# A change to a kernel

A Trainium2 kernel in Tile for eight cores. Each change is traced through the code before it is run; then its result is given, and at the end why.

## The inputs

From the reference program:

~~~python
D_MODEL = 1024
BATCH = 1
SEQ = 1024
DEPTH = 1
RET_HEADS = 4
RET_DK = 256
RET_DV = 512
RET_CHUNK = 128
RET_QK_W = RET_HEADS * RET_DK
RET_V_W = RET_HEADS * RET_DV
ATT_GROUPS = ((128, 1), (512, 4), (2048, 16))
N_ATT_GROUPS = len(ATT_GROUPS)
ATT_HEADS_PER_GROUP = 4
ATT_HEAD_DIM = 128
ATT_GROUP_W = ATT_HEADS_PER_GROUP * ATT_HEAD_DIM
N_ATT_HEADS = N_ATT_GROUPS * ATT_HEADS_PER_GROUP
REL_BUCKETS = 32
REL_MAX_DIST = 2048
D_FF = 4 * D_MODEL
N_BRANCHES = 2
RMS_EPS = 1e-6
GN_EPS = 1e-5
ROPE_BASE = 10000.0
IN_SIZES = ([RET_QK_W, RET_QK_W, RET_V_W, RET_V_W]
            + [ATT_GROUP_W] * (3 * N_ATT_GROUPS)
            + [D_MODEL] * N_BRANCHES)
IN_COLS = sum(IN_SIZES)
IN_OFFSETS = [sum(IN_SIZES[:i + 1]) for i in range(len(IN_SIZES) - 1)]
kernel_name = "hybrid_retention_dilated_attn_block"
_drawn_inputs = setup_float32
def setup_float32(seed: int = 0) -> dict:
    key = jax.random.key(0)
    ks = jax.random.split(key, 18)
    nrm = jax.random.normal
    f32 = jnp.float32
    return {
        "x": nrm(ks[0], (BATCH, SEQ, D_MODEL), f32),
        "c": nrm(ks[1], (BATCH, D_MODEL), f32),
        "w_ada": nrm(ks[2], (DEPTH, D_MODEL, 6 * D_MODEL), f32) * D_MODEL ** -0.5,
        "b_ada": nrm(ks[3], (DEPTH, 6 * D_MODEL), f32) * 0.02,
        "norm1_g": 1.0 + 0.02 * nrm(ks[4], (DEPTH, D_MODEL), f32),
        "w_in": nrm(ks[5], (DEPTH, D_MODEL, IN_COLS), f32) * D_MODEL ** -0.5,
        "rel_bias": nrm(ks[6], (REL_BUCKETS, N_ATT_HEADS), f32) * 0.5,
        "ret_gn_g": 1.0 + 0.02 * nrm(ks[7], (DEPTH, RET_V_W), f32),
        "ret_gn_b": 0.02 * nrm(ks[8], (DEPTH, RET_V_W), f32),
        "w_ret_out": nrm(ks[9], (DEPTH, RET_V_W, D_MODEL), f32) * RET_V_W ** -0.5,
        "w_att_out": nrm(ks[10], (DEPTH, ATT_GROUP_W, D_MODEL), f32) * ATT_GROUP_W ** -0.5,
        "w_o": nrm(ks[11], (DEPTH, D_MODEL, D_MODEL), f32) * D_MODEL ** -0.5,
        "norm2_g": 1.0 + 0.02 * nrm(ks[12], (DEPTH, D_MODEL), f32),
        "w_ff1": nrm(ks[13], (DEPTH, D_MODEL, D_FF), f32) * D_MODEL ** -0.5,
        "w_ff2": nrm(ks[14], (DEPTH, D_FF, D_MODEL), f32) * D_FF ** -0.5,
        "norm_f_g": 1.0 + 0.02 * nrm(ks[15], (D_MODEL,), f32),
    }
def setup_float32(seed=0):
    import zlib
    import numpy as np
    out = dict(_drawn_inputs(seed))
    spreads = {}
    factors = {'norm1_g': 5.291,
     'ret_gn_g': 21.418,
     'ret_gn_b': 21.525,
     'norm2_g': 13.749,
     'norm_f_g': 21.063,
     'rel_bias': 14.762}
    for name, (base, spread) in spreads.items():
        noise = np.random.default_rng([zlib.crc32(name.encode()), seed]).standard_normal(out[name].shape)
        drawn = base * np.exp(spread * noise) if base else spread * noise
        out[name] = __import__('jax').numpy.asarray(drawn.astype(out[name].dtype))
    for name, factor in factors.items():
        out[name] = (out[name] * factor).astype(out[name].dtype)
    return out
def setup_inputs():
    return {k: jnp.asarray(v).astype(jnp.bfloat16) for k, v in setup_float32(0).items()}
~~~

## The kernel

This version passes the check below.

~~~python
import contextlib
import math
import numpy as np
import ml_dtypes
from concourse import mybir, bass
from concourse.libnrt import PhysicalAddress, get_dma_mask_from_physical, logical_to_physical_core_id
BF = mybir.dt.bfloat16
F32 = mybir.dt.float32
AF = mybir.ActivationFunctionType
ALU = mybir.AluOpType
AX = mybir.AxisListType
G8 = [list(range(8))]
NEG = -1e30
POOL = mybir.EngineType.Pool
MANUAL = True
def input_shard_spec():
    return {
        "w_ff1": (None, None, "hbm"),
        "w_ff2": (None, "hbm", None),
    }
def _bucket(dist):
    d = np.maximum(dist, 1).astype(np.float32)
    large = 16 + (np.log(d / np.float32(16)) / np.float32(math.log(2048 / 16)) * np.float32(16)).astype(np.int32)
    large = np.minimum(large, 31)
    return np.where(dist < 16, dist, large)
R1N, R2N = 1152, 384
def _consts():
    bf = ml_dtypes.bfloat16
    oh = np.zeros((33, R1N + 2 * R2N), np.float32)
    def fill(col, bucket_dist, valid):
        if valid:
            oh[int(_bucket(np.array([bucket_dist]))[0]), col] = 1.0
        else:
            oh[32, col] = NEG
    for y in range(R1N):
        m = 639 - y
        fill(y, m, 0 <= m <= 128)
    for y in range(R2N):
        m = 255 - y
        fill(R1N + y, m * 4, 0 <= m <= 128)
        fill(R1N + R2N + y, (m // 4) * 16, m >= 0 and m % 4 == 0 and m // 4 <= 128)
    ident = np.eye(128, dtype=np.float32)
    J = ident[::-1]
    caus = (np.arange(128)[None, :] >= np.arange(128)[:, None]).astype(np.float32)
    cst = np.concatenate([ident, J, caus, np.ones((128, 128), np.float32)], axis=1)
    rot = np.zeros((8, 128, 4, 512), np.float32)
    flag = np.zeros((8, 128, 1), np.float32)
    hm = np.zeros((8, 128, 1), np.float32)
    inv = 10000.0 ** (-np.arange(128, dtype=np.float64) / 128)
    i = np.arange(512, dtype=np.float64)
    for r in range(8):
        p, h = r % 2, r // 2
        lg = np.log1p(-(2.0 ** (-5.0 - h)))
        ang = (np.float32(1) * (p * 512 + i).astype(np.float32))[None, :] * inv.astype(np.float32)[:, None]
        c, s = np.cos(ang.astype(np.float64)), np.sin(ang.astype(np.float64))
        qd, kd = np.exp(lg * (i - 256)), np.exp(lg * (256 - i)) / 16.0
        rot[r, :, 0], rot[r, :, 1] = c * qd, s * qd
        rot[r, :, 2], rot[r, :, 3] = c * kd, s * kd
        flag[r] = math.exp(lg * 512) if p else 0.0
        hm[r] = 0.0 if p else NEG
    return oh.astype(bf), cst.astype(bf), rot.astype(bf), np.concatenate([flag, hm], axis=2)
def _target(arm, tr):
    lg = int(arm.logical)
    ph = logical_to_physical_core_id(lg - lg % 8 + tr, arm.node_id_4, trn_type="TRN2")
    return PhysicalAddress.from_phys(ph), get_dma_mask_from_physical(arm.pa.phys, ph)
def _mask0(r):
    ph = [logical_to_physical_core_id(i, 0, trn_type="TRN2") for i in (r, 0)]
    return get_dma_mask_from_physical(*ph)
def kernel(tc, ins, outs):
    nc = tc.nc
    PE, DV, AC, GP, SY = nc.tensor, nc.vector, nc.scalar, nc.gpsimd, nc.sync
    pid = nc.partition_id()
    p_ = pid % 2
    h_ = pid // 2
    x = ins["x"][0]
    w_in = ins["w_in"][0].rearrange("(k p) c -> p k c", p=128)
    w_ada = ins["w_ada"][0].rearrange("(k p) c -> p k c", p=128)
    oh_d, cst_d, rot_d, fh_d = [nc.inline_tensor(a, name=n) for a, n in zip(_consts(), ["c_oh", "c_cst", "c_rot", "c_fh"])]
    rscr = nc.dram_tensor("rscr", (1, R1N + 2 * R2N), BF)
    with contextlib.ExitStack() as es:
        P = es.enter_context(tc.sbuf_pool(name="keep", bufs=1))
        pmm = es.enter_context(tc.psum_pool(name="pmm", bufs=5))
        ph1 = contextlib.ExitStack()
        psx_cm = contextlib.ExitStack()
        psx = psx_cm.enter_context(tc.psum_pool(name="psx", bufs=1))
        sb = ph1.enter_context(tc.sbuf_pool(name="ph1", bufs=1))
        if MANUAL:
            es.enter_context(tc.manual_schedule())
        def mm():
            return pmm.tile([128, 512], F32, name="mm", tag="mm")
        def tr(n=512):
            return pmm.tile([128, n], BF, name="tr", tag="mm")
        hist = []
        def load(out, in_, depth=4):
            i = SY.dma_start(out=out, in_=in_)
            i = getattr(i, "ins", i)
            if len(hist) >= depth:
                tc.add_manual_dep(i, hist[len(hist) - depth].name, mybir.DependencyInfo(mybir.DependencyClass.Sync, mybir.DependencyReason.DATA), reason="queue depth")
            hist.append(i)
        wt = P.tile([128, 512], BF, name="wt")
        DV.memset(wt[:], 0.25)
        def keep_warm(n, cols=512):
            m = psx.tile([128, 1536], F32, name="S", tag="S")
            for _ in range(n):
                PE.matmul(m[:, 0:cols], wt[:, 0:128], wt[:, 0:cols], start=True, stop=True)
        keep_warm(3)
        crow = sb.tile([1, 1024], BF, name="crow")
        AC.dma_start(out=crow[:], in_=ins["c"][:, :])
        xh = sb.tile([128, 4, 1024], BF, name="xh", tag="xh")
        wad1 = sb.tile([128, 8, 256], BF, name="wad1", tag="wad1")
        def load_x(b, n):
            SY.dma_start(out=xh[:, b:b + n, :], in_=x[bass.ds(p_ * 512 + b * 128, n * 128), :].rearrange("(b p) c -> p b c", p=128))
        load_x(0, 2)
        SY.dma_start(out=wad1[:], in_=w_ada[:, :, bass.ds(pid * 256, 256)])
        load_x(2, 1)
        load_x(3, 1)
        cst = P.tile([128, 512], BF, name="cst")
        vrow = sb.tile([56, 128], BF, name="vrow")
        AC.dma_start(out=cst[:, 0:128], in_=cst_d[:, 0:128])
        AC.dma_start(out=vrow[0:48, :], in_=ins["b_ada"][0].rearrange("(k p) -> k p", p=128))
        AC.dma_start(out=vrow[48:56, :], in_=ins["norm1_g"][0].rearrange("(k p) -> k p", p=128))
        ident, J, caus, ones = cst[:, 0:128], cst[:, 128:256], cst[:, 256:384], cst[:, 384:512]
        vrow2 = sb.tile([24, 128], BF, name="vrow2")
        fh = P.tile([128, 2], F32, name="fh")
        flag, hm = fh[:, 0:1], fh[:, 1:2]
        oh = sb.tile([33, R1N + 2 * R2N], BF, name="oh", tag="oh")
        rb = sb.tile([33, 3], BF, name="rb")
        DV.memset(rb[:], 1.0)
        def small_loads(n):
            if n == 0:
                SY.dma_start(out=oh[:], in_=oh_d[:, :])
                SY.dma_start(out=cst[:, 128:512], in_=cst_d[:, 128:512])
                SY.dma_start(out=rb[0:32, :].unsqueeze(2), in_=ins["rel_bias"].rearrange("b (g h) -> b g h", g=3)[:, :, bass.ds(h_, 1)])
                return
            SY.dma_start(out=fh[:], in_=fh_d[bass.ds(pid, 1)].rearrange("o p a -> (o p) a"))
            for r0, ap, n in ((0, ins["norm2_g"][0], 8), (8, ins["ret_gn_g"][0, bass.ds(h_ * 512, 512)], 4),
                              (12, ins["ret_gn_b"][0, bass.ds(h_ * 512, 512)], 4), (16, ins["norm_f_g"][:], 8)):
                SY.dma_start(out=vrow2[r0:r0 + n, :], in_=ap.rearrange("(k p) -> k p", p=128))
        mhalf = P.tile([128, 2], F32, name="mhalf")
        DV.memset(mhalf[:], -0.5)
        one1 = P.tile([1, 1], BF, name="one1")
        DV.memset(one1[:], 1.0)
        warm = P.tile([128, 1], F32, name="warm")
        AC.activation(warm[:], mhalf[:, 0:1], AF.Tanh)
        watt = P.tile([128, 8, 9, 128], BF, name="watt", tag="RA")
        wret = P.tile([128, 8, 1536], BF, name="wret", tag="RB")
        ATT0 = 6144
        order = [(1, 1), (2, 1), (0, 1), (1, 2), (2, 2), (0, 2), (0, 0), (1, 0), (2, 0)]
        slot = {gp: n for n, gp in enumerate(order)}
        def load_att(gp):
            g, part = gp
            load(watt[:, :, slot[gp], :], w_in[:, :, bass.ds(h_ * 128 + (ATT0 + (3 * g + part) * 512), 128)])
        cps = mm()
        for k in range(8):
            PE.matmul(cps[:, k:k + 1], crow[:, k * 128:(k + 1) * 128], one1[:], start=True, stop=True)
        th = sb.tile([128, 8], F32, name="th")
        AC.activation(th[:], cps[:, 0:8], AF.Tanh, scale=0.5)
        sc = P.tile([128, 8], BF, name="sc")
        sqt = [P.tile([128, 1024], BF, name="sq%d" % i) for i in range(2)]
        ssx = sb.tile([128, 5], F32, name="ssx")
        rsx = sb.tile([128, 4], F32, name="rsx")
        def x_sq(b, eng, cs=slice(0, 1024), col=None):
            col = b if col is None else col
            acc = ssx[:, col:col + 1]
            if eng == "a":
                AC.activation(sqt[0][:, cs], xh[:, b, cs], AF.Square, scale=1.0 / 32, accum_out=acc)
            else:
                DV.tensor_tensor_reduce(sqt[1][:, cs], xh[:, b, cs], xh[:, b, cs], 1.0 / 1024, 1e-6, ALU.mult, ALU.add, acc)
        x_sq(1, "v")
        DV.scalar_tensor_tensor(sc[:], th[:], 1.0, cps[:, 0:8], ALU.add, ALU.mult)
        keep_warm(9)
        vc = P.tile([128, 56], F32, name="vc")
        vc2 = P.tile([128, 24], F32, name="vc2")
        def modulation_mm(w, ntile, name):
            m = mm()
            for j in range(ntile):
                for k in range(8):
                    PE.matmul(m[:, j:j + 1], w[:, k, j * 128:(j + 1) * 128], sc[:, k:k + 1], start=(k == 0), stop=(k == 7))
            mine = P.tile([128, ntile], F32, name="modmine" + name)
            def out():
                i = DV.tensor_scalar(mine[:], m[:, 0:ntile], 0.5, None, ALU.mult)
                return getattr(i, "ins", i)
            return mine, out
        def modulation_gather(mine, dst, stream):
            with tc.collective(replica_groups=G8, shared_outs=[dst], sems=1, stream=stream) as cc:
                inc = cc.remote_dma_broadcast_einops(dst, mine[:], remote_sem=cc.sems[0], repeat="R p f -> S p R f")
                cc.wait_inc(cc.sems[0], inc, acquire=[dst])
        def x_rs(b0, b1, eps):
            if eps is not None:
                GP.tensor_scalar(ssx[:, eps:eps + 1], ssx[:, eps:eps + 1], 1e-6, None, ALU.add)
            GP.tensor_tensor(rsx[:, b0:b1], ssx[:, b0:b1], mhalf[:, 0:b1 - b0], ALU.pow)
        def x_scale(b):
            DV.tensor_scalar(xh[:, b, :], xh[:, b, :], rsx[:, b:b + 1], None, ALU.mult)
        def x_scale_half(b):
            AC.mul(xh[:, b, 512:1024], xh[:, b, 512:1024], rsx[:, b:b + 1])
            DV.tensor_scalar(xh[:, b, 0:512], xh[:, b, 0:512], rsx[:, b:b + 1], None, ALU.mult)
        hT = sb.tile([128, 8, 512], BF, name="hT")
        m1b = P.tile([128, 16], F32, name="m1b")
        A1 = P.tile([128, 8], F32, name="A1")
        B1 = m1b
        def affine(eng, out, in_, a, b):
            if eng == "v":
                DV.tensor_scalar(out, in_, a, b, ALU.mult, ALU.add)
            else:
                AC.activation(out, in_, AF.Identity, scale=a, bias=b)
        korder = tuple(range(8))
        kslot = [{0: (0, 0), 2: (0, 1), 4: (0, 2), 1: (1, 0), 3: (1, 1), 5: (1, 2), 6: (2, 0), 7: (2, 1)},
                 {k: (k % 2, k // 2) for k in range(8)}]
        def x_T_tiles(i):
            return [pmm.tile([128, n, 256], BF, name="tx", tag="mm") for n in ((3, 3, 2), (4, 4))[i]]
        def x_T(i, b, ts):
            for k in korder:
                t, n = kslot[i][k]
                PE.transpose(ts[t][:, n, b * 128:(b + 1) * 128], xh[:, 2 * i + b, k * 128:(k + 1) * 128], ident)
        def x_affine(i, ts, ks=korder):
            for k in ks:
                t, n = kslot[i][k]
                affine("vav"[t], hT[:, k, i * 256:(i + 1) * 256], ts[t][:, n, :], A1[:, k:k + 1], B1[:, k:k + 1])
        def k_half(g, i, m, hook={}):
            for n, k in enumerate(korder):
                if k in hook:
                    hook[k]()
                PE.matmul(m[:, i * 256:(i + 1) * 256], watt[:, k, slot[(g, 1)], :], hT[:, k, i * 256:(i + 1) * 256], start=(n == 0), stop=(n == 7))
        mod1 = P.tile([128, 8, 2], F32, name="mod1")
        load(watt[:, 0:4, 0, :], w_in[:, 0:4, bass.ds(h_ * 128 + (ATT0 + 2048), 128)])
        with tc.collective(replica_groups=G8, shared_outs=[mod1[:]], sems=1, stream="m1") as cc:
            x_sq(0, "a")
            x_rs(0, 2, 0)
            mine, gate = modulation_mm(wad1, 2, "m1")
            hist += [gate()] * 4
            inc = cc.remote_dma_broadcast_einops(mod1[:], mine[:], remote_sem=cc.sems[0], repeat="R p f -> S p R f")
            keep_warm(1)
            x_scale(0)
            vps = tr(56)
            PE.transpose(vps[:], vrow[:], ident[0:56, 0:56])
            DV.tensor_copy(vc[:], vps[:])
            x_scale(1)
            x_sq(2, "a")
            x_sq(3, "a", slice(0, 512))
            x_sq(3, "v", slice(512, 1024), 4)
            x_rs(2, 3, 2)
            GP.tensor_tensor(ssx[:, 3:4], ssx[:, 3:4], ssx[:, 4:5], ALU.add)
            x_rs(3, 4, None)
            ts0 = x_T_tiles(0)
            x_T(0, 0, ts0)
            x_T(0, 1, ts0)
            cc.wait_inc(cc.sems[0], inc, acquire=[mod1[:]])
        load(watt[:, 4:8, 0, :], w_in[:, 4:8, bass.ds(h_ * 128 + (ATT0 + 2048), 128)])
        load_att(order[1])
        DV.tensor_tensor(m1b[:], mod1[:].rearrange("p r f -> p (r f)"), vc[:, 0:16], ALU.add)
        DV.scalar_tensor_tensor(A1[:], m1b[:, 8:16], 1.0, vc[:, 48:56], ALU.add, ALU.mult)
        x_affine(0, ts0, (0, 1))
        x_scale(2)
        ts1 = x_T_tiles(1)
        x_affine(0, ts0, (2, 3, 4, 5, 6))
        x_scale_half(3)
        x_affine(0, ts0, (7,))
        mk = [psx.tile([128, 1536], F32, name="S", tag="S")]
        k_half(1, 0, mk[0], {2: lambda: x_T(1, 0, ts1), 7: lambda: x_T(1, 1, ts1)})
        x_affine(1, ts1)
        mk.append(mm())
        k_half(2, 0, mk[1])
        for gp in order[2:5]:
            load_att(gp)
        small_loads(0)
        load_att(order[5])
        small_loads(1)
        for gp in order[6:9]:
            load_att(gp)
        xo = P.tile([128, 1024], BF, name="xo")
        for q in range(2):
            load(xo[64 * q:64 * q + 64, :], x[bass.ds(pid * 64 + 512 * q, 64), :])
        load(wret[:, :, 256:512], w_in[:, :, bass.ds(h_ * 256 + 1024, 256)])
        rot = sb.tile([128, 4, 512], BF, name="rot")
        load(rot[:], rot_d[bass.ds(pid, 1)].rearrange("o p a b -> (o p) a b"))
        def bias_rows():
            nch = (R1N + 2 * R2N) // 128
            rps = mm()
            for c in range(nch):
                g = 0 if c < R1N // 128 else 1 + (c - R1N // 128) // (R2N // 128)
                PE.matmul(rps[:, c:c + 1], oh[:, c * 128:(c + 1) * 128], rb[:, g:g + 1], start=True, stop=True)
            rcol = sb.tile([128, nch], BF, name="rcol")
            DV.tensor_copy(rcol[:], rps[:, 0:nch])
            def turn():
                t = tr(128)
                PE.transpose(t[0:nch, :], rcol[:], ident)
                rrow = sb.tile([nch, 128], BF, name="rrow")
                DV.tensor_copy(rrow[:], t[0:nch, :])
                SY.dma_start(out=rscr[:, :].rearrange("o (c p) -> (o c) p", p=128), in_=rrow[:])
            return turn
        M1 = sb.tile([128, 4, 640], BF, name="M1")
        M23 = sb.tile([128, 2, 256], BF, name="M23")
        rs = rscr[:, :]
        def overlap(off, pstep, n):
            return bass.AP(tensor=rs.tensor, offset=off, ap=[[pstep, 128], [1, n]])
        def bias_tiles():
            for g in range(2):
                SY.dma_start(out=M23[:, g, :], in_=overlap(R1N + g * R2N, 1, 256))
            for r in range(4):
                SY.dma_start(out=M1[:, r, :], in_=overlap(3 - r, 4, 640))
            DV.tensor_scalar(M1[:, :, 0:128], M1[:, :, 0:128], hm, None, ALU.add)
            DV.tensor_scalar(M23[:, :, 0:128], M23[:, :, 0:128], hm, None, ALU.add)
        def proj_T(w, hh, n=512):
            m = mm()
            for k in range(8):
                PE.matmul(m[:, 0:n], w(k), hh[:, k, :], start=(k == 0), stop=(k == 7))
            return m
        evn = [0]
        def evac(out, in_, scale=None, eng=None):
            evn[0] += 1
            if eng is None:
                eng = "v" if evn[0] % 2 else "a"
            if eng == "v":
                if scale is None:
                    DV.tensor_copy(out, in_)
                else:
                    DV.tensor_scalar(out, in_, scale, None, ALU.mult)
            else:
                if scale is None:
                    AC.copy(out, in_)
                else:
                    AC.mul(out, in_, scale)
        kvsend = sb.tile([128, 2304], BF, name="kvsend")
        kvrecv = sb.tile([128, 2304], BF, name="kvrecv")
        k1own = sb.tile([128, 512], BF, name="k1own")
        v1own = sb.tile([128, 4, 128], BF, name="v1own")
        for j, (g, dst) in enumerate(((1, kvsend[:, 0:512]), (2, kvsend[:, 512:1024]), (0, k1own[:]))):
            if j < 2:
                k_half(g, 1, mk[j])
            else:
                mk.append(mm())
                for n, k in enumerate(korder):
                    PE.matmul(mk[2][:], watt[:, k, slot[(g, 1)], :], hT[:, k, :], start=(n == 0), stop=(n == 7))
            evac(dst, mk[j][:, 0:512], eng="vav"[j])
        evac(kvsend[:, 2048:2176], k1own[:, 384:512])
        hTv = hT[:].rearrange("p k (l r) -> p k r l", r=4)
        for r in range(4):
            m = mm()
            for k in range(8):
                PE.matmul(m[:, 0:256], hTv[:, k, r, :], watt[:, k, 3:5, :].rearrange("p a b -> p (a b)"), start=(k == 0), stop=(k == 7))
            evac(kvsend[:, 1024 + r * 256:1024 + (r + 1) * 256], m[:, 0:256])
            if r == 1:
                turn = bias_rows()
                t = tr(24)
                PE.transpose(t[:], vrow2[:], ident[0:24, 0:24])
                DV.tensor_copy(vc2[:], t[:])
            if r == 2:
                turn()
        for b in (3, 0, 1, 2):
            m = mm()
            for k in range(8):
                PE.matmul(m[:, 0:128], hT[:, k, b * 128:(b + 1) * 128], watt[:, k, 5, :], start=(k == 0), stop=(k == 7))
            evac(v1own[:, b, :], m[:, 0:128])
            if b == 3:
                evac(kvsend[:, 2176:2304], v1own[:, 3, :])
        def exchange(dst, src, stream):
            with tc.collective(replica_groups=G8, shared_outs=[dst], sems=1, stream=stream) as cc:
                for arm in tc.SwitchCoreId([POOL], n=256):
                    pa, mask = _target(arm, (int(arm.logical) % 8) ^ 1)
                    cc.remote_dma(dst, src, remote_sem=cc.sems[0], pid=pa.pnc, routing_id=pa.rid, dma_engine_mask=mask)
                    cc.wait_inc(cc.sems[0], bin(mask).count("1"), acquire=[dst])
        exchange(kvrecv[:], kvsend[:], "kv")
        for n in range(2):
            load(wret[:, :, 512 + 256 * n:768 + 256 * n], w_in[:, :, bass.ds(h_ * 512 + 2048 + 256 * n, 256)])
            if n == 0:
                bias_tiles()
                load(wret[:, :, 0:256], w_in[:, :, bass.ds(h_ * 256, 256)])
        for n in range(2):
            load(wret[:, :, 1024 + 256 * n:1280 + 256 * n], w_in[:, :, bass.ds(h_ * 512 + 4096 + 256 * n, 256)])
        wad2 = sb.tile([128, 8, 512], BF, name="wad2", tag="xh")
        for n in range(2):
            load(wad2[:, :, 256 * n:256 * n + 256], w_ada[:, :, bass.ds(pid * 512 + 2048 + 256 * n, 256)])
        wg = P.tile([128, 8, 2048], BF, name="wg", tag="R1")
        for n in range(8):
            load(wg[:, :, n * 256:(n + 1) * 256], w_in[:, :, 10752 + n * 256:10752 + (n + 1) * 256])
        wao = P.tile([128, 4, 1024], BF, name="wao")
        for n in range(2):
            load(wao[:, :, 512 * n:512 * n + 512], ins["w_att_out"][0].rearrange("(k p) c -> p k c", p=128)[:, :, 512 * n:512 * n + 512])
        aq = sb.tile([128, 3, 512], BF, name="aq")
        for g in range(3):
            m = proj_T(lambda k, g=g: watt[:, k, slot[(g, 0)], :], hT)
            evac(aq[:, g, :], m[:, ::-1], 128 ** -0.5)
        ysend = sb.tile([128, 8, 5, 64], BF, name="ysend")
        yrecv = P.tile([128, 8, 5, 64], BF, name="yrecv")
        ySa = ysend[:, :, 4, :].rearrange("p s (l r) -> p s l r", r=4)
        es_, dens, pTs = {}, {}, {}
        def att_scores(r):
            S = psx.tile([128, 1536], F32, name="S", tag="S")
            q = [aq[:, g, :].rearrange("p (l r) -> p r l", r=4)[:, 3 - r, :] for g in range(3)]
            def kk(buf, g):
                return buf[:, (g - 1) * 512:g * 512].rearrange("p (l r) -> p r l", r=4)[:, r, :]
            PE.matmul(S[:, 0:128], q[0], kvrecv[:, 2048:2176], start=True, stop=True)
            PE.matmul(S[:, 128:512], q[0], k1own[:, 0:384], start=True, stop=True)
            PE.matmul(S[:, 512:640], q[0], k1own[:, 384:512], start=True, stop=True)
            PE.matmul(S[:, 640:768], q[1], kk(kvrecv, 1), start=True, stop=True)
            PE.matmul(S[:, 768:896], q[1], kk(kvsend, 1), start=True, stop=True)
            PE.matmul(S[:, 896:1024], q[2], kk(kvrecv, 2), start=True, stop=True)
            PE.matmul(S[:, 1024:1152], q[2], kk(kvsend, 2), start=True, stop=True)
            nm = sb.tile([128, 2], F32, name="nm", tag="nm", bufs=2)
            DV.tensor_tensor_reduce(S[:, 0:640], S[:, 0:640], M1[:, r, :], -1.0, 3e38, ALU.add, ALU.min, nm[:, 0:1])
            DV.tensor_tensor_reduce(S[:, 640:1152], S[:, 640:1152], M23[:].rearrange("p a b -> p (a b)"), -1.0, nm[:, 0:1], ALU.add, ALU.min, nm[:, 1:2])
            e = sb.tile([128, 1152], BF, name="e", tag="e", bufs=2)
            den = sb.tile([128, 1], F32, name="den", tag="den", bufs=2)
            AC.activation(e[:], S[:, 0:1152], AF.Exp, scale=-1.0, bias=nm[:, 1:2], accum_out=den[:])
            es_[r], dens[r] = e, den
        band = ((0, 32), (0, 64), (32, 96), (64, 128), (96, 128))
        boff = (0, 32, 96, 160, 224)
        def att_norm(r):
            e, den = es_[r], dens[r]
            DV.reciprocal(den[:], den[:])
            DV.tensor_scalar(e[:], e[:], den[:], None, ALU.mult)
        def att_T(r):
            e = es_[r]
            pT = sb.tile([128, 768], BF, name="pT", tag="pT", bufs=2)
            t = tr(512)
            for c in range(4):
                PE.transpose(t[:, c * 128:(c + 1) * 128], e[:, 640 + c * 128:768 + c * 128], J)
            evac(pT[:, 0:512], t[:], eng="v")
            t = tr(256)
            for c, (l0, l1) in enumerate(band):
                PE.matmul(t[:, boff[c]:boff[c] + l1 - l0], e[:, c * 128:(c + 1) * 128], J[:, l0:l1], is_transpose=True)
            evac(pT[:, 512:768], t[:], eng="a")
            pTs[r] = pT
        def att_AV(r):
            o, pT = mm(), pTs[r]
            for c in range(4):
                b_, g = (kvrecv, kvsend)[c % 2], c // 2
                v = b_[:, 1024 + r * 256 + g * 128:1024 + r * 256 + (g + 1) * 128]
                PE.matmul(o[:, 0:128], v, pT[:, c * 128:(c + 1) * 128], start=(c == 0), stop=False)
            for c, (l0, l1) in enumerate(band):
                v = v1own[:, c - 1, :] if c else kvrecv[:, 2176:2304]
                PE.matmul(o[:, l0:l1], v, pT[:, 512 + boff[c]:512 + boff[c] + l1 - l0], start=False, stop=(c == 4))
            DV.tensor_copy(ySa[:, :, :, r], o[:, 0:128].rearrange("p (s l) -> p s l", s=8))
        def rotary_mm(w0):
            a = []
            for t in range(2):
                m = proj_T(lambda k, t=t: wret[:, k, w0 + t * 128:w0 + (t + 1) * 128], hT)
                s = sb.tile([128, 512], BF, name="rt", tag="rt", bufs=4)
                AC.copy(s[:], m[:])
                a.append(s)
            return a
        def rotary_mul(a, out, ci, o):
            c, s = rot[:, ci, :], rot[:, ci + 1, :]
            u, v, op = ((c, s, ALU.subtract), (s, c, ALU.add))[o]
            t1 = sb.tile([128, 512], BF, name="rt1", tag="rt1", bufs=2)
            t2 = sb.tile([128, 512], BF, name="rt2", tag="rt2", bufs=2)
            DV.tensor_tensor(t1[:], a[0][:], u, ALU.mult)
            DV.tensor_tensor(t2[:], a[1][:], v, ALU.mult)
            DV.tensor_tensor(out[:, o, :], t1[:], t2[:], op)
        rkT = sb.tile([128, 2, 512], BF, name="rkT")
        rqT = sb.tile([128, 2, 512], BF, name="rqT")
        rv = sb.tile([128, 4, 512], BF, name="rv")
        rkn = sb.tile([128, 4, 256], BF, name="rkn")
        stsend = sb.tile([128, 2, 512], BF, name="stsend")
        strecv = sb.tile([128, 2, 512], BF, name="strecv")
        st0 = sb.tile([128, 2, 512], BF, name="st0")
        sgg = sb.tile([128, 4, 512], BF, name="sgg", tag="oh")
        sgb = sb.tile([128, 4, 512], BF, name="sgb", tag="wad1")
        def ret_v(b):
            m = mm()
            for k in range(8):
                PE.matmul(m[:], hT[:, k, b * 128:(b + 1) * 128], wret[:, k, 512:1024], start=(k == 0), stop=(k == 7))
            evac(rv[:, b, :], m[:])
        def ret_kT():
            for b2 in range(2):
                t = tr(512)
                for b in (2 * b2, 2 * b2 + 1):
                    for d in range(2):
                        PE.transpose(t[:, (b % 2) * 256 + d * 128:(b % 2) * 256 + (d + 1) * 128], rkT[:, d, b * 128:(b + 1) * 128], ident)
                evac(rkn[:, 2 * b2:2 * b2 + 2, :].rearrange("p a b -> p (a b)"), t[:])
        def ret_state():
            for d in range(2):
                m = mm()
                for b in range(4):
                    PE.matmul(m[:], rkn[:, b, d * 128:(d + 1) * 128], rv[:, b, :], start=(b == 0), stop=(b == 3))
                evac(stsend[:, d, :], m[:])
        gt = {}
        def ret_g_tanh(t4):
            m = gm0[t4] = proj_T(lambda k: wret[:, k, 1024 + t4 * 128:1024 + (t4 + 1) * 128], hT)
            gt[t4] = sb.tile([128, 512], BF, name="tt", tag="tt", bufs=2)
            def act():
                AC.activation(gt[t4][:], m[:], AF.Tanh, scale=0.5)
            return act
        def ret_g_post(t4):
            sg = sb.tile([128, 512], BF, name="sg", tag="sg", bufs=2)
            DV.scalar_tensor_tensor(sg[:], gt[t4][:], 1.0, gm0[t4][:], ALU.add, ALU.mult)
            DV.tensor_scalar(sgg[:, t4, :], sg[:], gnh[:, t4:t4 + 1], None, ALU.mult)
            DV.tensor_scalar(sgb[:, t4, :], sg[:], gnh[:, 4 + t4:5 + t4], None, ALU.mult)
        gm0 = {}
        sT = {}
        def ret_scores(jb):
            m = mm()
            n = 512 - 128 * jb
            for d in range(2):
                PE.matmul(m[:, 0:n], rkT[:, d, jb * 128:(jb + 1) * 128], rqT[:, d, jb * 128:512], start=(d == 0), stop=(d == 1))
            s = sb.tile([128, n], BF, name="sT%d" % jb)
            DV.tensor_tensor(s[:, 0:128], m[:, 0:128], caus, ALU.mult)
            if n > 128:
                AC.copy(s[:, 128:n], m[:, 128:n])
            sT[jb] = s
        gnh = P.tile([128, 8], F32, name="gnh")
        outs_, rons = {}, {}
        def ret_out(ib):
            m = pm3.tile([128, 512], F32, name="ro", tag="ro") if ib else mm()
            last = ib + 2
            for jb in range(ib + 1):
                PE.matmul(m[:], sT[jb][:, (ib - jb) * 128:(ib - jb + 1) * 128], rv[:, jb, :], start=(jb == 0), stop=False)
            for d in range(2):
                PE.matmul(m[:], rqT[:, d, ib * 128:(ib + 1) * 128], st0[:, d, :], start=False, stop=(ib + 1 + d == last))
            st = sb.tile([128, 6], F32, name="bst", tag="bst", bufs=2)
            DV.bn_stats(st[:], m[:])
            mv = sb.tile([128, 2], F32, name="mv", tag="mv", bufs=2)
            DV.bn_aggr(mv[:], st[:])
            rs_ = sb.tile([128, 4], F32, name="rs_", tag="rs_", bufs=2)
            GP.tensor_scalar(rs_[:, 1:2], mv[:, 1:2], 1e-5, None, ALU.add)
            GP.tensor_tensor(rs_[:, 0:1], rs_[:, 1:2], mhalf[:, 0:1], ALU.pow)
            GP.tensor_scalar(rs_[:, 2:3], mv[:, 0:1], -1.0, None, ALU.mult)
            GP.tensor_tensor(rs_[:, 3:4], rs_[:, 2:3], rs_[:, 0:1], ALU.mult)
            outs_[ib] = (m, rs_)
        def ret_norm(ib):
            m, rs_ = outs_[ib]
            ron = sb.tile([128, 512], BF, name="ron", tag="ron", bufs=2)
            AC.activation(ron[:], m[:], AF.Identity, scale=rs_[:, 0:1], bias=rs_[:, 3:4])
            rons[ib] = ron
        def ret_fin(ib, ron):
            t = tr(512)
            for d in range(4):
                PE.transpose(t[:, d * 128:(d + 1) * 128], ron[:, d * 128:(d + 1) * 128], ident)
            cs = slice(ib * 128, (ib + 1) * 128)
            yt = sb.tile([128, 4, 128], BF, name="yt", tag="yt", bufs=2)
            DV.tensor_tensor(yt[:], t[:].rearrange("p (d i) -> p d i", d=4), sgg[:, :, cs], ALU.mult)
            DV.tensor_tensor(ysend[:, 2 * ib:2 * ib + 2, 0:4, :].rearrange("p s d i -> p d s i"), yt[:].rearrange("p d (s i) -> p d s i", s=2),
                             sgb[:, :, cs].rearrange("p d (s i) -> p d s i", s=2), ALU.add)
        DV.tensor_scalar(gnh[:], vc2[:, 8:16], 0.5, None, ALU.mult)
        sso = P.tile([128, 2], F32, name="sso")
        xon = sqt[1]
        hoT = P.tile([128, 8, 128], BF, name="hoT")
        xoT = P.tile([128, 8, 128], BF, name="xoT")
        def own_T(src, q):
            t = tr(512)
            for j in range(4):
                k = 4 * q + j
                PE.transpose(t[:, j * 128:(j + 1) * 128], src[:, k * 128:(k + 1) * 128], ident)
            return t
        AC.activation(sqt[0][:], xo[:], AF.Square, accum_out=sso[:, 0:1])
        DV.tensor_scalar(sso[:, 0:1], sso[:, 0:1], 1.0 / 1024, 1e-6, ALU.mult, ALU.add)
        GP.tensor_tensor(sso[:, 1:2], sso[:, 0:1], mhalf[:, 0:1], ALU.pow)
        DV.tensor_scalar(xon[:], xo[:], sso[:, 1:2], None, ALU.mult)
        def own_norm():
            for q in range(2):
                t = own_T(xon, q)
                for j in range(4):
                    k = 4 * q + j
                    affine("va"[q], hoT[:, k, :], t[:, j * 128:(j + 1) * 128], A1[:, k:k + 1], B1[:, k:k + 1])
        a = rotary_mm(256)
        att_scores(0)
        rotary_mul(a, rkT, 2, 0)
        ret_v(0)
        att_norm(0)
        rotary_mul(a, rkT, 2, 1)
        ret_v(1)
        att_T(0)
        a = rotary_mm(0)
        att_AV(0)
        att_scores(1)
        rotary_mul(a, rqT, 0, 0)
        ret_v(2)
        att_norm(1)
        ret_v(3)
        ret_kT()
        att_T(1)
        rotary_mul(a, rqT, 0, 1)
        ret_state()
        exchange(strecv[:], stsend[:], "st")
        att_AV(1)
        att_scores(2)
        ret_scores(0)
        ret_scores(1)
        ret_scores(2)
        ret_scores(3)
        t0 = ret_g_tanh(0)
        t0()
        mod2 = P.tile([128, 8, 4], F32, name="mod2")
        mine2, m2out = modulation_mm(wad2, 4, "m2")
        att_norm(2)
        att_T(2)
        m2out()
        ret_g_post(0)
        t1 = ret_g_tanh(1)
        t1()
        att_AV(2)
        att_scores(3)
        psx_cm.close()
        pm3_cm = contextlib.ExitStack()
        pm3 = pm3_cm.enter_context(tc.psum_pool(name="pm3", bufs=3, reuse_waits="tile"))
        DV.tensor_scalar(st0[:], strecv[:], flag, None, ALU.mult)
        ret_g_post(1)
        t2 = ret_g_tanh(2)
        t2()
        ret_out(0)
        t3 = ret_g_tanh(3)
        att_norm(3)
        att_T(3)
        ret_g_post(2)
        ret_norm(0)
        ret_out(1)
        att_AV(3)
        t3()
        ret_g_post(3)
        ret_out(2)
        ret_norm(1)
        own_norm()
        ret_out(3)
        ret_fin(0, rons[0])
        tg = P.tile([128, 16, 128], BF, name="tg")
        gm = {}
        def gates(q, half):
            if half == 0:
                gm[q] = mm()
            m = gm[q]
            for j in range(2 * half, 2 * half + 2):
                ct = 4 * q + j
                for k in range(8):
                    PE.matmul(m[:, j * 128:(j + 1) * 128], wg[:, k, ct * 128:(ct + 1) * 128], hoT[:, k, :], start=(k == 0), stop=(k == 7))
            if half == 1:
                AC.activation(tg[:, 4 * q:4 * q + 4, :].rearrange("p a b -> p (a b)"), m[:], AF.Tanh, scale=0.5)
        ret_norm(2)
        ret_fin(1, rons[1])
        gates(0, 0)
        ret_norm(3)
        ret_fin(2, rons[2])
        gates(0, 1)
        gates(1, 0)
        ret_fin(3, rons[3])
        with tc.collective(replica_groups=G8, shared_outs=[yrecv[:]], sems=1, stream="y") as cc:
            inc = cc.remote_dma_broadcast_einops(yrecv[:].rearrange("p r t a -> p r (t a)"), ysend[:].rearrange("p s t a -> p s (t a)"), remote_sem=cc.sems[0], rearrange="R p S f -> S p R f")
            cc.wait_inc(cc.sems[0], inc, acquire=[yrecv[:]])
        modulation_gather(mine2, mod2[:], "m2")
        gates(1, 1)
        for q in range(2):
            t = own_T(xo, q)
            evac(xoT[:, 4 * q:4 * q + 4, :].rearrange("p a b -> p (a b)"), t[:], eng="va"[q])
        for q in (2, 3):
            gates(q, 0)
            gates(q, 1)
        identf = P.tile([64, 64], F32, name="identf")
        DV.tensor_copy(identf[:], ident[0:64, 0:64])
        onesf = P.tile([64, 128], F32, name="onesf")
        DV.memset(onesf[:], 1.0)
        epsc = P.tile([128, 1], F32, name="epsc")
        DV.memset(epsc[:], 1e-6)
        AC.activation(warm[:], epsc[:], AF.Sqrt)
        m2b = P.tile([128, 32], F32, name="m2b")
        A2 = P.tile([128, 8], F32, name="A2")
        g1h = P.tile([128, 8], F32, name="g1h")
        B2, g2, gf = m2b[:, 8:16], m2b[:, 24:32], vc2[:, 16:24]
        def mod2_use():
            DV.tensor_tensor(m2b[:], mod2[:].rearrange("p r f -> p (r f)"), vc[:, 16:48], ALU.add)
            DV.tensor_scalar(g1h[:], m2b[:, 0:8], 0.5, None, ALU.mult)
            DV.scalar_tensor_tensor(A2[:], m2b[:, 16:24], 1.0, vc2[:, 0:8], ALU.add, ALU.mult)
        pm3_cm.close()
        ph1.close()
        sb = es.enter_context(tc.sbuf_pool(name="ph2", bufs=1, reuse_waits="tile"))
        pm2 = es.enter_context(tc.psum_pool(name="pm2", bufs=2, reuse_waits="tile"))
        psu = es.enter_context(tc.psum_pool(name="psu", bufs=1, reuse_waits="tile"))
        wro_d = ins["w_ret_out"][0].rearrange("(k p) c -> p k c", p=128)
        wro = [P.tile([128, 16, 512], BF, name="wro%d" % n, tag=t) for n, t in enumerate(("RA", "RB"))]
        for n in range(8):
            q, k8 = n // 2, n % 2
            load(wro[q // 2][:, 8 * k8:8 * k8 + 8, (q % 2) * 256:(q % 2) * 256 + 256], wro_d[:, 8 * k8:8 * k8 + 8, q * 256:(q + 1) * 256])
        wo = sb.tile([128, 8, 1024], BF, name="wo")
        for n in range(4):
            load(wo[:, :, 256 * n:256 * n + 256], ins["w_o"][0].rearrange("(k p) c -> p k c", p=128)[:, :, 256 * n:256 * n + 256])
        wf1 = sb.tile([128, 8, 2048], BF, name="wf1")
        for n in range(8):
            load(wf1[:, :, n * 256:(n + 1) * 256], ins["w_ff1"][0].rearrange("(k p) c -> p k c", p=128)[:, :, n * 256:(n + 1) * 256])
        wf2 = P.tile([128, 16, 1024], BF, name="wf2", tag="R1")
        for n in range(8):
            q, k8 = n // 2, n % 2
            load(wf2[:, 8 * k8:8 * k8 + 8, q * 256:(q + 1) * 256], ins["w_ff2"][0].rearrange("(k p) c -> p k c", p=128)[:, 8 * k8:8 * k8 + 8, q * 256:(q + 1) * 256], depth=2)
        def flat(t, c0, c1):
            return t[:, c0:c1, :].rearrange("p a b -> p (a b)")
        yr = yrecv[:]
        mg = sb.tile([128, 8, 128], BF, name="mg")
        W = [slice(0, 64), slice(64, 128)]
        x1T = sb.tile([128, 8, 128], F32, name="x1T")
        h2T = sb.tile([128, 8, 128], BF, name="h2T")
        y1 = sb.tile([128, 8, 128], BF, name="y1")
        u2s = {}
        def rstd(ss_ps, name):
            n = ss_ps.shape[0]
            r = sb.tile([n, 2], F32, name="rw" + name)
            AC.activation(r[:, 0:1], ss_ps, AF.Sqrt, scale=1.0 / 1024, bias=epsc[0:n, :])
            DV.reciprocal(r[:, 1:2], r[:, 0:1])
            return r[:, 1:2]
        def att_proj(w):
            m = mm()
            for ct in range(8):
                for h in range(4):
                    PE.matmul(m[:, ct * 64:(ct + 1) * 64], wao[:, h, ct * 128:(ct + 1) * 128], yr[:, 2 * h + w, 4, :], start=(h == 0), stop=(h == 3))
            u2 = sb.tile([128, 8, 64], BF, name="u2", tag="u2", bufs=2)
            DV.scalar_tensor_tensor(u2[:], tg[:, 8:16, W[w]], 1.0, m[:].rearrange("p (c a) -> p c a", c=8), ALU.add, ALU.mult)
            u2s[w] = u2
        def ret_proj(w, hook={}):
            for c4 in range(2):
                m = mm()
                for j in range(4):
                    ct = 4 * c4 + j
                    if ct in hook:
                        hook[ct]()
                    for kt in range(16):
                        h, t = kt // 4, kt % 4
                        PE.matmul(m[:, j * 64:(j + 1) * 64], wro[c4][:, kt, j * 128:(j + 1) * 128], yr[:, 2 * h + w, t, :], start=(kt == 0), stop=(kt == 15))
                    if ct + 0.5 in hook:
                        hook[ct + 0.5]()
                cs = slice(4 * c4, 4 * c4 + 4)
                u1 = sb.tile([128, 4, 64], BF, name="u1", tag="u1", bufs=2)
                DV.scalar_tensor_tensor(u1[:], tg[:, cs, W[w]], 1.0, m[:, 0:256].rearrange("p (c a) -> p c a", c=4), ALU.add, ALU.mult)
                DV.tensor_tensor(mg[:, cs, W[w]], u1[:], u2s[w][:, cs, :], ALU.add)
        def w_o(w, hook={}):
            sq = sb.tile([128, 8, 64], BF, name="sqw", tag="sqw", bufs=2)
            for ct in range(8):
                if ct % 2 == 0:
                    m = mm()
                for k in range(8):
                    PE.matmul(m[:, (ct % 2) * 64:(ct % 2 + 1) * 64], wo[:, k, ct * 128:(ct + 1) * 128], mg[:, k, W[w]], start=(k == 0), stop=(k == 7))
                if ct % 2:
                    for c in (ct - 1, ct):
                        DV.scalar_tensor_tensor(x1T[:, c, W[w]], m[:, (c % 2) * 64:(c % 2 + 1) * 64], g1h[:, c:c + 1], xoT[:, c, W[w]], ALU.mult, ALU.add)
                    AC.activation(sq[:, ct - 1:ct + 1, :], x1T[:, ct - 1:ct + 1, W[w]], AF.Square)
                    if ct % 4 == 3:
                        ks = slice(ct - 3, ct + 1)
                        GP.tensor_tensor(y1[:, ks, W[w]], x1T[:, ks, W[w]], A2[:, ks].unsqueeze(2).broadcast_to([128, 4, 64]), ALU.mult)
                    if ct in hook:
                        hook[ct]()
            return sq
        def sumsq(sq, ps, cts=range(8)):
            for ct in cts:
                PE.matmul(ps, sq[:, ct, :], ones[:, 0:1], start=(ct == 0), stop=(ct == 7))
        rps = {}
        dgs = {}
        def diag(w, r):
            dgs[w] = sb.tile([64, 64], F32, name="dg%d" % w)
            DV.tensor_scalar(dgs[w][:], identf[:], r, None, ALU.mult)
        def bcast(w):
            rps[w] = pmm.tile([128, 64], F32, name="rp", tag="mm")
            PE.matmul(rps[w][:], onesf[:], dgs[w][:], start=True, stop=True)
        def h2(w):
            for n in range(2):
                ks = slice(4 * n, 4 * n + 4)
                tn = sb.tile([128, 4, 64], BF, name="tn", tag="tn", bufs=2)
                DV.tensor_tensor(tn[:], y1[:, ks, W[w]], rps[w][:].unsqueeze(1).broadcast_to([128, 4, 64]), ALU.mult)
                DV.tensor_tensor(h2T[:, ks, W[w]], tn[:], B2[:, ks].unsqueeze(2).broadcast_to([128, 4, 64]), ALU.add)
        sps = psu.tile([128, 512], F32, name="sps", tag="sps")
        uo = sb.tile([128, 16, 128], BF, name="uo")
        um = sb.tile([128, 16, 128], BF, name="um")
        def ff1(hh, u, cols, q, hook={}, per=None):
            n = cols.stop - cols.start
            per = per or 512 // n
            m = mm()
            for j in range(per):
                ct = per * q + j
                for k in range(8):
                    PE.matmul(m[:, j * n:(j + 1) * n], wf1[:, k, ct * 128:(ct + 1) * 128], hh[:, k, cols], start=(k == 0), stop=(k == 7))
                if ct in hook:
                    hook[ct]()
            rl = sb.tile([128, per, n], BF, name="rl", tag="rl", bufs=2)
            AC.activation(rl[:].rearrange("p a b -> p (a b)"), m[:, 0:per * n], AF.Relu)
            DV.tensor_tensor(u[:, per * q:per * (q + 1), cols], rl[:], rl[:], ALU.mult)
        ss = [sps[0:64, 0:1], sps[0:64, 1:2]]
        att_proj(0)
        ret_proj(0)
        att_proj(1)
        mod2_use()
        sqA = w_o(0)
        def norm_a():
            sumsq(sqA, ss[0])
            diag(0, rstd(ss[0], "a"))
        ret_proj(1, {2: norm_a, 3.5: lambda: (bcast(0), h2(0))})
        sqB = []
        def norm_b():
            sumsq(sqB[0], ss[1])
            diag(1, rstd(ss[1], "b"))
        ff1(h2T, uo, W[0], 0, per=4, hook={2: lambda: sqB.append(w_o(1))})
        ff1(h2T, uo, W[0], 1, per=4, hook={6: norm_b})
        ff1(h2T, uo, W[0], 2, per=4, hook={9: lambda: (bcast(1), h2(1))})
        ff1(h2T, uo, W[0], 3, per=4)
        h2m = sb.tile([128, 8, 128], BF, name="h2m")
        exchange(h2m[:], h2T[:], "h2")
        for q in range(2):
            ff1(h2T, uo, W[1], q)
        for q in range(4):
            ff1(h2m, um, slice(0, 128), q)
        fsend = sb.tile([128, 8, 128], BF, name="fsend")
        frecv = sb.tile([128, 8, 128], BF, name="frecv")
        for c2 in range(4):
            m = mm()
            for ks in (range(12), range(12, 16)) if c2 == 0 else (range(16),):
                for j in range(2):
                    ct = 2 * c2 + j
                    for k in ks:
                        PE.matmul(m[:, j * 128:(j + 1) * 128], wf2[:, k, ct * 128:(ct + 1) * 128], um[:, k, :], start=(k == 0 and (j == 0 or c2 > 0)), stop=(k == 15 and (j == 1 or c2 > 0)))
            for j in range(2):
                ct = 2 * c2 + j
                if c2 % 2:
                    DV.tensor_scalar(fsend[:, ct, :], m[:, j * 128:(j + 1) * 128], g2[:, ct:ct + 1], None, ALU.mult)
                else:
                    AC.mul(fsend[:, ct, :], m[:, j * 128:(j + 1) * 128], g2[:, ct:ct + 1])
        exchange(frecv[:], fsend[:], "ff")
        F = [slice(0, 80), slice(80, 128)]
        HC = [slice(0, 320), slice(640, 1024), slice(320, 640)]
        orecv = [P.tile([F[i].stop - F[i].start, 8, 1024], BF, name="orecv%d" % i, tag=t) for i, t in enumerate(("RA", "RB"))]
        prow = psu.tile([128, 512], F32, name="sps", tag="sps")
        fin_state = []
        def ff2_own(w, hook={}):
            n = F[w].stop - F[w].start
            x2 = sb.tile([128, 8, n], BF, name="x2%d" % w)
            xg = sb.tile([128, 8, n], BF, name="xg%d" % w)
            sq = sb.tile([128, 8, n], BF, name="sqf%d" % w)
            to = [pm2.tile([128, 640], BF, name="to", tag="to") for _ in range(2)]
            ps = prow[0:n, w:w + 1]
            def fin(*cts):
                sumsq(sq, ps, cts)
                for ct in cts:
                    PE.transpose(to[ct // 5][0:n, (ct % 5) * 128:(ct % 5 + 1) * 128], xg[:, ct, :], ident)
            groups = ((0, 1), (2, 3), (4, 5), (6, 7)) if w == 0 else ((0, 1), (2, 3), (4, 5), (6,), (7,))
            for c2, cts in enumerate(groups):
                m = mm()
                for j, ct in enumerate(cts):
                    for k in range(16):
                        PE.matmul(m[:, j * n:(j + 1) * n], wf2[:, k, ct * 128:(ct + 1) * 128], uo[:, k, F[w]], start=(k == 0), stop=(k == 15))
                if c2 in hook:
                    hook[c2]()
                if c2 == 0 and w == 0:
                    DV.tensor_tensor(x1T[:], frecv[:], x1T[:], ALU.add)
                for j, ct in enumerate(cts):
                    DV.scalar_tensor_tensor(x2[:, ct, :], m[:, j * n:(j + 1) * n], g2[:, ct:ct + 1], x1T[:, ct, F[w]], ALU.mult, ALU.add)
                AC.activation(sq[:, cts[0]:cts[-1] + 1, :], x2[:, cts[0]:cts[-1] + 1, :], AF.Square)
                for ct in cts:
                    DV.tensor_scalar(xg[:, ct, :], x2[:, ct, :], gf[:, ct:ct + 1], None, ALU.mult)
                if w == 1 and c2 > 2:
                    fin(*(range(4), (4, 5))[c2 - 3])
            return to, ps, fin
        def finish(w, to, ps):
            n = F[w].stop - F[w].start
            r = rstd(ps, "f%d" % w)
            os_ = sb.tile([n, 1024], BF, name="osend%d" % w)
            for c in (0, 320):
                DV.tensor_scalar(os_[:, c:c + 320], to[0][0:n, c:c + 320], r, None, ALU.mult)
            AC.mul(os_[:, 640:1024], to[1][0:n, 0:384], r)
            return os_
        total = sum(bin(_mask0(r)).count("1") for r in range(1, 8))
        with tc.collective(replica_groups=G8, shared_outs=[o[:] for o in orecv], sems=6, stream="out") as cc:
            def send(w, os_):
                for arm in tc.SwitchCoreId([POOL], n=256):
                    rk = int(arm.logical) % 8
                    pa, mask = _target(arm, 0)
                    if rk:
                        for n, cs in enumerate(HC):
                            cc.remote_dma(orecv[w][:, rk, cs], os_[:, cs], remote_sem=cc.sems[3 * w + n], pid=pa.pnc, routing_id=pa.rid, dma_engine_mask=mask)
                    else:
                        if w == 0:
                            cc.wait_entry_barrier(synchronizes=[orecv[0][:], orecv[1][:]])
                        for n in range(3):
                            cc.wait_inc(cc.sems[3 * w + n], total, acquire=[orecv[w][:, 1:, HC[n]]])
            toA, psA, finA = ff2_own(0)
            osA = []
            def wave_a():
                finA(*range(6))
                finA(6, 7)
                osA.append(finish(0, toA, psA))
                send(0, osA[0])
            toB, psB, finB = ff2_own(1, {0: wave_a})
            finB(6)
            finB(7)
            osB = finish(1, toB, psB)
            send(1, osB)
        od = outs[0][0].rearrange("(q r a) c -> q a r c", q=2, r=8)
        for w, os_ in enumerate((osA[0], osB)):
            with tc.If(pid == 0):
                for n in range(-1, 3):
                    cs = HC[n]
                    for q in range(2):
                        lo, hi = max(F[w].start, 64 * q), min(F[w].stop, 64 * q + 64)
                        a, b = slice(lo - 64 * q, hi - 64 * q), slice(lo - F[w].start, hi - F[w].start)
                        if lo < hi and n < 0:
                            SY.dma_start(out=od[q][a, 0, :], in_=os_[b, :])
                        elif lo < hi:
                            SY.dma_start(out=od[q][a, 1:, cs], in_=orecv[w][b, 1:, cs])
~~~

## The check

Each version is built for the chip and then run in the instruction-level simulator with its race detector on. The run must end, and the outputs must be finite and agree with the reference within bounds. A version can fail by a data race, a semaphore race, a deadlock, NaN or inf, wrong values, a read of memory that it has not written, or a refusal by the build. The simulator fills memory that was never written with NaN and refuses most reads of bytes that still belong to an earlier tile. Tile gives a tile its slot at its first write; tiles of one tag take their slots in the order in which the code first writes them, while other ready work may be reordered; a deadlock over slots is found when the kernel is built.

## Change 1, to the kernel above

~~~diff
--- before.py
+++ after.py
@@ -469,11 +469,14 @@
                         PE.transpose(t[:, (b % 2) * 256 + d * 128:(b % 2) * 256 + (d + 1) * 128], rkT[:, d, b * 128:(b + 1) * 128], ident)
                 evac(rkn[:, 2 * b2:2 * b2 + 2, :].rearrange("p a b -> p (a b)"), t[:])
         def ret_state():
+            ms = [mm(), mm()]
+            for arm in tc.Switch({mybir.EngineType.PE: p_}, 2):
+                for d in range(2):
+                    for b in range(4 if arm == 0 else 1):
+                        if arm == 0:
+                            PE.matmul(ms[d][:], rkn[:, b, d * 128:(d + 1) * 128], rv[:, b, :], start=(b == 0), stop=(b == 3))
             for d in range(2):
-                m = mm()
-                for b in range(4):
-                    PE.matmul(m[:], rkn[:, b, d * 128:(d + 1) * 128], rv[:, b, :], start=(b == 0), stop=(b == 3))
-                evac(stsend[:, d, :], m[:])
+                evac(stsend[:, d, :], ms[d][:])
         gt = {}
         def ret_g_tanh(t4):
             m = gm0[t4] = proj_T(lambda k: wret[:, k, 1024 + t4 * 128:1024 + (t4 + 1) * 128], hT)
@@ -502,11 +505,13 @@
         outs_, rons = {}, {}
         def ret_out(ib):
             m = pm3.tile([128, 512], F32, name="ro", tag="ro") if ib else mm()
-            last = ib + 2
-            for jb in range(ib + 1):
+            for jb in range(ib):
                 PE.matmul(m[:], sT[jb][:, (ib - jb) * 128:(ib - jb + 1) * 128], rv[:, jb, :], start=(jb == 0), stop=False)
-            for d in range(2):
-                PE.matmul(m[:], rqT[:, d, ib * 128:(ib + 1) * 128], st0[:, d, :], start=False, stop=(ib + 1 + d == last))
+            for arm in tc.Switch({mybir.EngineType.PE: p_}, 2):
+                PE.matmul(m[:], sT[ib][:, 0:128], rv[:, ib, :], start=(ib == 0), stop=(arm == 0))
+                if arm:
+                    for d in range(2):
+                        PE.matmul(m[:], rqT[:, d, ib * 128:(ib + 1) * 128], st0[:, d, :], start=False, stop=(d == 1))
             st = sb.tile([128, 6], F32, name="bst", tag="bst", bufs=2)
             DV.bn_stats(st[:], m[:])
             mv = sb.tile([128, 2], F32, name="mv", tag="mv", bufs=2)
~~~

### Trace

1. The diff, in order.
   - `ret_state`, hunk 1: two `mm()` tiles `ms[0]`, `ms[1]` (pool `pmm`, tag "mm", 5 banks) replace one per `d`. The four state matmuls per `d` move into `tc.Switch({mybir.EngineType.PE: p_}, 2)`, guarded by `if arm == 0`. The two `evac(stsend[:, d, :], ms[d][:])` stay outside the switch.
   - `ret_out`, hunk 2: the `jb` loop stops before `ib`. The diagonal matmul and the two `st0` matmuls move into a second PE switch, with the `st0` pair only in arm 1. `last` goes away.

2. What the switch selects: `p_ = pid % 2`. Cores 0, 2, 4, 6 take arm 0 and cores 1, 3, 5, 7 take arm 1. Only PE is named, so DV and AC do not branch and execute the evacuations on every core.

3. Hunk 2 for `ret_out(0)`: the first loop is empty. Arm 0 issues `PE.matmul(m[:], sT[0][:, 0:128], rv[:, 0, :], start=True, stop=True)`. Arm 1 issues the same with `stop=False`, then `d=0` with stop False and `d=1` with stop True. Does every core write all of `m`? Yes: 128 x 512 fp32, one full bank, before `DV.bn_stats(st[:], m[:])`.

4. Hunk 2 for `ib=1`: `jb=0` uses `sT[0][:, 128:256]` with start True; the diagonal uses `sT[1][:, 0:128]` with start False. The old slice `(ib - jb) * 128` at `jb=ib` is 0:128, so the operand agrees. For `ib=3`: `jb` 0, 1, 2 use columns 384:512, 256:384, 128:256 of `sT[0..2]`, all inside widths 512, 384, 256; then `sT[3][:, 0:128]`, width 128. Exactly one start per group on either arm.

5. Are the even cores' values changed by losing the `st0` term? `flag[r] = math.exp(lg * 512) if p else 0.0`, and `st0 = strecv * flag`, so on even cores the term was zero for finite `strecv`. Dropping it keeps the result. Odd cores still add `rqT.T @ st0`. The Trainium skill says a matmul without `first_mm` adds where the bit is set, and the group's start has set the bits of this bank. Hunk 2 closes as equivalent.

6. Hunk 1 on an even core, say core 0. `d=0`: `b=0` start True, `b=1`, `b=2`, `b=3` stop True into `ms[0]`; then the same for `d=1` into `ms[1]`. Each bank is filled by 128 x 512 fp32. Both evacuations then read complete sums. `stsend` is right on this core, and it is the core whose state its odd neighbour needs.

7. Slots for the two tiles: both are open at once, where formerly each was evacuated after its own group. `pmm` has 5 slots. Before `ret_state` the tag's users are `ret_v(3)`, the two `tr(512)` of `ret_kT`, and the two transposes of `att_T(1)`, all with readers already issued. Neither of the new tiles' first writes depends on the evacuation of the other, so two of five banks suffice. No wait cycle.

8. Hunk 1 on an odd core, say core 1: `arm == 1`. The loop `for b in range(4 if arm == 0 else 1)` makes one trip with `b=0`, and `if arm == 0` is false. For `d=0` and `d=1` nothing at all is emitted. Arm 1 of the switch holds no matmul.

9. Question: does anything else write `ms[0]` or `ms[1]` on odd cores before the evacuation? The tiles are local to `ret_state`; the only names used are `ms[d]` in that matmul and in `evac`. No memset, no transpose, no other alias. So on cores 1, 3, 5, 7 there is no write to either tile.

10. Does the read still happen there? `evac(stsend[:, d, :], ms[d][:])` becomes `DV.tensor_copy` or `AC.copy` over all 128 x 512 elements, unconditionally. At build time the arm-0 matmul counts as the first write, so a slot is given and the dependency is recorded; the build has no reason visible in these lines to stop. At run time on core 1, the reading engine proceeds past the switch and reads a bank in which the last actual write was by an earlier "mm" tile, such as a projection or a transpose.

11. Would that be harmless by value? The odd core's `stsend` goes by `exchange(strecv[:], stsend[:], "st")` to the even neighbour, where `flag` is 0.0 and the product `st0` is no longer read by any arm-0 matmul. Finite stale data would thus not reach the output. The intent of the change is therefore visible: the odd core's state is not needed.

12. That harmlessness does not meet the check. The simulator refuses most reads of bytes that still belong to an earlier tile. The banks of `pmm` have been used by many tiles by this point (`cps`, the `tx` tiles, the projections), so these are exactly such bytes; had they been fresh they would be NaN. Either way the read at `evac` on odd cores is of memory the tile's owner has not written.

13. Remaining places. The exchange still sends from every core, so its semaphore counts are unchanged. In `ret_scores` and later, the tag order "mm" is the same with both tiles allocated in order. The operands `rkn` and `rv` are unchanged. The Trainium skill on PSUM says different engines on one bank and quadrant collide if unsynchronised; the evacuation follows the switch's matmul by Tile's dependency, so no collision is added.

14. Weighing. Hunk 2 is sound on both arms. Hunk 1 leaves `ms[0]` and `ms[1]` without any write on four of eight cores, yet they are evacuated on all. This is met on every schedule, at the first `evac` in `ret_state` on an odd core, well before any output is compared. The forecast is a read of bytes that still hold another tile's data. The one doubt is whether the check on ownership moves with the tile's allocation rather than the executed write, in which case the dead value would pass.

Verdict before the run: it reads memory that it has not written, or goes out of bounds (chance of passing: 8 in 100).

### Result

The version failed with a data race.

~~~text
concourse.bass_interp.WorkerRaceCondition: Worker process crashed during simulation: 6 (exit code 1), 8 (exit code 1)
Worker 6 raised bass_rust.PsumBankConflict: PSUM bank conflict (core 5): Activation READ(mm_1247) and the earlier DVE READ(tr_1215) both use PSUM bank 0, partitions 0-31, and nothing orders them: the earlier instruction is DVE instruction #68 and engine Activation is only synchronized with DVE instructions through #67. Two engines may not access one 2048-byte PSUM bank within the same 32-partition quadrant at the same time, reads included and whether or not their bytes overlap (here partitions 0-127 on DVE and 0-127 on Activation): the bank is one single-ported RAM per partition and the hardwa [cut]
Prior Instruction I-1220 : DVE TensorCopy wait:S[PE_88]>=315 out=[dt.bfloat16@rkn_1044_set:[[1024, 128], [1, 512]]] in=[dt.bfloat16@tr_1215_set:[[512, 128], [1, 512]]]  update:S[DVE_88]++1 layer=timed_kernel
Current Instruction I-1258 : ACT TensorCopy wait:S[PE_88]>=336 out=[dt.bfloat16@stsend_1045_set+512:[[1024, 128], [1, 512]]] in=[dt.float32@mm_1247_set:[[512, 128], [1, 512]]]  update:S[Activation_88]++1 layer=timed_kernel
Prior Instruction Traceback:
File "kernel.py", line 575, in kernel
ret_kT()
File "kernel.py", line 470, in ret_kT
evac(rkn[:, 2 * b2:2 * b2 + 2, :].rearrange("p a b -> p (a b)"), t[:])
File "kernel.py", line 315, in evac
DV.tensor_copy(out, in_)
~~~

## Trying a fix

On core 5 the ACT copy of mm_1247 into `stsend` at +512, thus `ms[1]`, races the DVE copy of tr_1215 into `rkn`, the first transpose tile of `ret_kT`. After that tile come the second one, two of `att_T(1)`, `ms[0]` and `ms[1]`: with five slots, `ms[1]` takes its bank 0. Only a PE write to `ms[1]` would carry the wait for DVE #68 to ACT. `if arm == 0:` leaves arm 1 without one, so reaching `S[PE_88]>=336` proves nothing about #68; ACT knows DVE only through #67. Steps 8 to 10 saw the missing write; the ordering is lost with it. The message is cut after "hardwa". Arm 1 must write each tile before its evacuation; one full-bank matmul supplies both order and finite data and keeps the saving. `ret_out` writes in both arms.

~~~diff
--- before.py
+++ after.py
@@ -474,6 +474,5 @@
                 for d in range(2):
                     for b in range(4 if arm == 0 else 1):
-                        if arm == 0:
-                            PE.matmul(ms[d][:], rkn[:, b, d * 128:(d + 1) * 128], rv[:, b, :], start=(b == 0), stop=(b == 3))
+                        PE.matmul(ms[d][:], rkn[:, b, d * 128:(d + 1) * 128], rv[:, b, :], start=(b == 0), stop=(b == 3 or arm == 1))
             for d in range(2):
                 evac(stsend[:, d, :], ms[d][:])
~~~

Odd cores now write all of `ms[0]` and `ms[1]` with one started and stopped matmul per `d`, after the bank's earlier reader. Their partial state is finite, and the even receiver multiplies it by a zero `flag` and never uses it in arm 0. Even cores still sum four blocks. The remaining risk is whether the slot wait is placed in both arms when the first write lies inside a switch; `ret_out(0)` rests on the same thing. Chance of passing: 84 in 100.

The patched version passed the check.

The run confirms that one matmul per `d` in arm 1 passes, with the first writes inside the switch; the patched version was not run on a chip. It cures the fault and gives up two of the eight skipped state matmuls on odd cores. "Only a PE write to `ms[1]`" is too narrow: a `b=0` matmul into `ms[0]` also waits for DVE #68, since it reads `rkn`. `ret_out` needs no mending.

## Why change 1 failed

The PSUM page of the Trainium skill decides: two engines may not use one bank and quadrant at once, reads included. Before the change the state matmuls stood between the two readers on every core: PE waited for the copies that fill `rkn`, and each evacuation waited for PE.

On a chip, that page measured `PSUM_COLLISION` (status 1004) for ScalarE and VectorE reads that overlap. That overlap on this kernel was not run.

The trace in hindsight. Step 13 went wrong: "the evacuation follows the switch's matmul by Tile's dependency, so no collision is added". Step 8 had just shown that arm 1 has no matmul, so on odd cores there was nothing to carry the wait.

Step 7 rightly found no wait cycle, but it stopped at "all with readers already issued"; issued is not completed. Its list of five earlier tiles begins with `ret_v(3)`, so rotating slots would give that bank to `ms[0]` and the next one to `ms[1]`. The alternation in `evac`, where `evn` counts every call, then puts the old and the new reader of `ms[1]`'s bank on different engines.

Steps 8 to 10 rightly found the unwritten tiles. Steps 12 and 14 then forecast an ownership refusal, which step 14 placed on every schedule and at the first `evac` with one doubt left, without asking what orders the reader behind the bank's previous reader. The run reported a race instead, and at the second `evac`, so the forecast of step 14 named the wrong failure. The unwritten read is absent from the patched version, where the arm 1 matmul writes all 512 columns of each tile.

To carry over. When a switch arm drops the only PE write of a PSUM tile that another engine still reads after the join, check what then orders that reader behind the bank's previous user, since the dropped matmul carried that wait.
